# A change to a kernel

A Trainium2 kernel in Tile. Each change is traced through the code before it is run; then its result is given, and at the end why.

## The inputs

From the reference program:

~~~python
D_MODEL = 2048
BATCH = 1
SEQ = 256
DEPTH = 2
N_MIXERS = 2
NORM_EPS = 1e-6
S5_GROUP = 16
S5_GROUPS = D_MODEL // S5_GROUP
S5_STATE = 64
S5_CHUNK = 1024
HEAD_DIM = 64
N_HEADS = D_MODEL // HEAD_DIM
KV_HEADS = N_HEADS // 8
GROUP = N_HEADS // KV_HEADS
Q_DIM = N_HEADS * HEAD_DIM
KV_DIM = KV_HEADS * HEAD_DIM
QKV_DIM = Q_DIM + 2 * KV_DIM
WINDOW = 128
ATTN_BLOCK = 128
D_FF = ((8 * D_MODEL // 3 + 255) // 256) * 256
kernel_name = "hybrid_s5_swa_sink_alibi_swiglu"
_drawn_inputs = setup_inputs
def setup_inputs(seed: int = 0) -> dict:
    key = jax.random.key(seed)
    ks = jax.random.split(key, 20)
    n_a = (DEPTH + 1) // 2
    n_b = DEPTH // 2
    nrm = jax.random.normal
    f32 = jnp.float32
    x = nrm(ks[0], (BATCH, SEQ, D_MODEL), f32)
    norm_mix = 1.0 + 0.02 * nrm(ks[1], (DEPTH, D_MODEL), f32)
    s5_a_re = -0.5 * jnp.exp(0.05 * nrm(ks[2], (n_a, S5_GROUPS, S5_STATE), f32))
    s5_a_im = math.pi * jnp.arange(S5_STATE, dtype=f32)[None, None, :] + 0.02 * nrm(ks[3], (n_a, S5_GROUPS, S5_STATE), f32)
    s5_log_step = jax.random.uniform(ks[4], (n_a, S5_GROUPS), f32, minval=math.log(1e-3), maxval=math.log(1e-1))
    s5_b_re = nrm(ks[5], (n_a, S5_GROUPS, S5_STATE, S5_GROUP), f32) * (2 * S5_GROUP) ** -0.5
    s5_b_im = nrm(ks[6], (n_a, S5_GROUPS, S5_STATE, S5_GROUP), f32) * (2 * S5_GROUP) ** -0.5
    s5_c_re = nrm(ks[7], (n_a, S5_GROUPS, S5_GROUP, S5_STATE), f32) * S5_STATE ** -0.5
    s5_c_im = nrm(ks[8], (n_a, S5_GROUPS, S5_GROUP, S5_STATE), f32) * S5_STATE ** -0.5
    s5_d = nrm(ks[9], (n_a, D_MODEL), f32)
    s5_w_glu = nrm(ks[10], (n_a, D_MODEL, 2 * D_MODEL), f32) * D_MODEL ** -0.5
    attn_w_qkv = nrm(ks[11], (n_b, D_MODEL, QKV_DIM), f32) * D_MODEL ** -0.5
    attn_b_qkv = 0.02 * nrm(ks[12], (n_b, QKV_DIM), f32)
    attn_sinks = 0.5 * nrm(ks[13], (n_b, N_HEADS), f32)
    attn_w_o = nrm(ks[14], (n_b, Q_DIM, D_MODEL), f32) * Q_DIM ** -0.5
    norm_ffn = 1.0 + 0.02 * nrm(ks[15], (DEPTH, D_MODEL), f32)
    ffn_w_gate = nrm(ks[16], (DEPTH, D_MODEL, D_FF), f32) * D_MODEL ** -0.5
    ffn_w_up = nrm(ks[17], (DEPTH, D_MODEL, D_FF), f32) * D_MODEL ** -0.5
    ffn_w_down = nrm(ks[18], (DEPTH, D_FF, D_MODEL), f32) * D_FF ** -0.5
    norm_final = 1.0 + 0.02 * nrm(ks[19], (D_MODEL,), f32)
    return {"x": x, "norm_mix": norm_mix, "s5_a_re": s5_a_re, "s5_a_im": s5_a_im,
            "s5_log_step": s5_log_step, "s5_b_re": s5_b_re, "s5_b_im": s5_b_im,
            "s5_c_re": s5_c_re, "s5_c_im": s5_c_im, "s5_d": s5_d, "s5_w_glu": s5_w_glu,
            "attn_w_qkv": attn_w_qkv, "attn_b_qkv": attn_b_qkv, "attn_sinks": attn_sinks,
            "attn_w_o": attn_w_o, "norm_ffn": norm_ffn, "ffn_w_gate": ffn_w_gate,
            "ffn_w_up": ffn_w_up, "ffn_w_down": ffn_w_down, "norm_final": norm_final}
def setup_inputs(seed=0):
    import zlib
    import numpy as np
    out = dict(_drawn_inputs(seed))
    spreads = {}
    factors = {'norm_mix': 4.409,
     's5_a_re': 8.0,
     'attn_b_qkv': 3.699,
     'norm_ffn': 2.814,
     'norm_final': 2.913}
    for name, (base, spread) in spreads.items():
        noise = np.random.default_rng([zlib.crc32(name.encode()), seed]).standard_normal(out[name].shape)
        drawn = base * np.exp(spread * noise) if base else spread * noise
        out[name] = __import__('jax').numpy.asarray(drawn.astype(out[name].dtype))
    for name, factor in factors.items():
        out[name] = (out[name] * factor).astype(out[name].dtype)
    return out
~~~

## The kernel

This version passes the check below. Parts that the changes do not touch are left out, as marked.

~~~python
from contextlib import ExitStack
from functools import partial
import concourse.bass as bass
import concourse.tile as tile
from concourse import mybir
from concourse._compat import with_exitstack
from concourse.masks import make_identity
F32 = mybir.dt.float32
F32R = mybir.dt.float32r
I32 = mybir.dt.int32
AF = mybir.ActivationFunctionType
ALU = mybir.AluOpType
AX = mybir.AxisListType
PSUM = bass.MemoryType.PSUM
P = 128
D = 2048
T = 256
KT = D // P
NCH = D // 512
EPS = 1e-6
FF = 5632
FFC = FF // 512
PAIR_ORDER = (0, 1, 2, 3, 5, 4, 6, 7)
EARLY_SEVEN = ((0, 4), (0, 2, 6))
SEVEN = (0, 2, 3, 4, 6)
G = 128
NS = 64
GC = 16
EARLY = 4
LEAD = 20
L = 4
NK = T // L
PAIRS = G // 2
HEADS = 32
HD = 64
WIN = 128
NEG = -1.0e30
MAGIC = 12582912.0
SIN_C = (-1.66666666e-01, 8.33333097e-03, -1.98408609e-04, 2.75252571e-06, -2.38889893e-08)
COS_C = (-0.5, 4.16666665e-02, -1.38888842e-03, 2.48010396e-05, -2.75246582e-07, 1.99073248e-09)
EXP_C = (1.0, 0.5, 0.16666415, 0.04166635, 0.00837516, 0.00139411)
def bc(ap, axis, n):
    v = ap.unsqueeze(axis)
    shape = list(v.shape)
    shape[axis] = n
    return v.to_broadcast(shape)
@with_exitstack
def kernel_body(
    ctx: ExitStack,
    tc: tile.TileContext,
    x, norm_mix, a_re, a_im, log_step, b_re, b_im, c_re, c_im, d_skip, w_glu,
    w_qkv, b_qkv, sinks, w_o, norm_ffn, w_gate, w_up, w_down, norm_final, out,
):
    nc = tc.nc
    V, S, PL, PE = nc.vector, nc.scalar, nc.gpsimd, nc.tensor
    uid = [0]
    def nm(s):
        uid[0] += 1
        return f"{s}_{uid[0]}"
    x = x[0]
    out = out[0]
    cp = ctx.enter_context(tc.tile_pool(name="cp", bufs=1))
    pp = ctx.enter_context(tc.tile_pool(name="pp", bufs=4))
    wq = ctx.enter_context(tc.tile_pool(name="wq", bufs=2))
    ps = ctx.enter_context(tc.tile_pool(name="ps", bufs=8, space=PSUM))
    def bank(shape, name="ps"):
        return ps.tile(shape, F32, tag="ps", name=nm(name))
    def turned_tile(name):
        return pp.tile([P, 2, 4, T], F32R, tag="b8", name=nm(name))
    def normed_tile(name):
        return wp.tile([P, 2, 4, T], F32R, tag="xt", name=nm(name), bufs=4)
    class Weights:
        def __init__(self):
            self.src, self.raw, self.hl = [], [], []
            self.third = None
            self.pool = None
            self.used = 0
            self.limit = 0
            self.wide = None
        def add(self, *aps, seven=False, wide=False):
            self.src.append((aps, seven, wide))
        def load(self, upto):
            while len(self.raw) < min(upto, len(self.src)):
                i = len(self.raw)
                aps = self.src[i][0]
                if self.src[i][2] and i % 4 > 1 and self.pool:
                    t = self.pool.tile([P, 4, 512], F32, tag="rx", name=nm("rx"), bufs=2)
                else:
                    t = pp.tile([P, 4, 512], F32, tag="raw", name=nm("raw"), bufs=2)
                v = t.rearrange("p (k s) n -> p s k n", s=len(aps))
                for s, ap in enumerate(aps):
                    nc.sync.dma_start(v[:, s], ap.rearrange("(a p) n -> p a n", p=P))
                self.raw.append(t)
        def place(self, i):
            if i in (1, 4):
                return self.third()
            pool, n = (wp, 1) if i % 3 == 1 else (wq, 2)
            return pool.tile([P, 2, 4, 512], F32R, tag="w", name=nm("w"), bufs=n)
        def high(self, i, keep=lambda ins: ins):
            self.load(i + 1)
            w = self.place(i)
            keep(S.activation(w[:, 0], self.raw[i], AF.Copy))
            self.hl.append((w[:, 0], w[:, 1]))
        def low(self, i, keep=lambda ins: ins, e=V):
            hi, lo = self.hl[i]
            keep(e.tensor_tensor(lo, self.raw[i], hi.bitcast(F32), op=ALU.subtract))
        def sevenths(self, i):
# ... lines 108 to 110 left out
            d = self.pool.tile([P, 2, 3, 512], F32R, tag="sd", name=nm("sd"), bufs=1)
            f = self.pool.tile([P, 4, 512], F32, tag="sf", name=nm("sf"), bufs=1)
# ... lines 113 to 121 left out
        def split(self, upto):
            while len(self.hl) < min(upto, len(self.src)):
                i = len(self.hl)
                if self.src[i][1]:
                    self.sevenths(i)
                else:
                    keep = tc.keep_in_program_order if i and self.src[i - 1][1] else lambda ins: ins
                    self.high(i, keep)
                    self.low(i, keep)
        def next(self):
            i = self.used
            self.used += 1
            self.split(min(i + 3, self.limit))
            n = 7 if self.src[min(i + 6, len(self.src) - 1)][2] else 5
            self.load(i + n)
            return self.hl[i]
    W = Weights()
    G_ORDER = [(0, half, q) for qs in ((0, 2), (1, 3)) for half in range(2) for q in qs]
    G_ORDER += [(c, half, q) for c in range(1, NCH) for half in range(2) for q in range(4)]
    for c, half, q in G_ORDER:
        W.add(w_glu[0, 512 * q : 512 * (q + 1), D * half + 512 * c : D * half + 512 * (c + 1)])
    TWO_ORDER = [(n, q) for n in (0, 1) for q in range(3)] + [(0, 3), (1, 3)]
    def sevens(c):
        return EARLY_SEVEN[c] if c < len(EARLY_SEVEN) else SEVEN
    def add_ffn(i):
        def gu(c):
            for p in PAIR_ORDER:
                W.add(*(w[i, 256 * p : 256 * (p + 1), 512 * c : 512 * (c + 1)] for w in (w_up, w_gate)),
                      seven=p in sevens(c), wide=True)
        def down(c):
            for n in range(NCH):
                W.add(w_down[i, 512 * c : 512 * (c + 1), 512 * n : 512 * (n + 1)], wide=True)
        ffn_order(gu, down)
    def ffn_order(gu, down):
        for c in range(FFC):
            gu(c)
            if c > 0:
                down(c - 1)
        down(FFC - 1)
    add_ffn(0)
    for c, q in [((4, 0)[n], q) for n, q in TWO_ORDER] + [(c, q) for c in (1, 2, 3) for q in range(4)]:
        W.add(w_qkv[0, 512 * q : 512 * (q + 1), 512 * c : 512 * (c + 1)])
    O_ORDER = [(n, q) for qs in ((0, 1), (2,), (3,)) for n in (0, 1) for q in qs]
    O_ORDER += [(n, q) for n in (2, 3) for q in range(4)]
    for n, q in O_ORDER:
        W.add(w_o[0, 512 * q : 512 * (q + 1), 512 * n : 512 * (n + 1)])
    add_ffn(1)
    ident = cp.tile([P, P], F32, name="ident")
    make_identity(nc, ident)
    gcol = cp.tile([P, 3, KT], F32, name="gcol")
    cp.tile([P, 16], F32, name="pad")
    left = []
    slots = []
    def s5(early_piece):
        st = ExitStack()
        with st:
            sp = st.enter_context(tc.tile_pool(name="s5", bufs=1))
            pin = tc.keep_in_program_order
            class Ordered:
                def __init__(self, e):
                    self.e, self.on = e, True
                def __getattr__(self, op):
                    f = getattr(self.e, op)
                    return (lambda *a, **k: pin(f(*a, **k))) if self.on else f
            V, S, PL, PE = (Ordered(e) for e in (nc.vector, nc.scalar, nc.gpsimd, nc.tensor))
            def big(shape, name):
                return sp.tile(shape, F32, tag="b8", name=nm(name), bufs=5)
            def lent(shape, name):
                return pp.tile(shape, F32, tag="b8", name=nm(name))
            def rows(g2):
                return slice(g2 * NS, (g2 + 1) * NS)
            Vt = [sp.tile([P, NK, 2, 32], F32, tag=f"V{hf}", name=f"V{hf}") for hf in range(2)]
            W.third = lambda: sp.tile([P, 2, 4, 512], F32R, tag="V0", name=nm("w3"))
            U = sp.tile([P, 4, 16, NK], F32, name="U")
            early = ExitStack()
            ep = early.enter_context(tc.tile_pool(name="s5early", bufs=1))
            are = sp.tile([G, NS], F32, name="are")
            aim = sp.tile([G, NS], F32, name="aim")
            ls = ep.tile([G, 1], F32, name="ls")
            nrow = ep.tile([2, D // 2], F32, name="nrow")
            Bn = ep.tile([G, 3, NS, GC], F32, name="Bn")
            Cn = pp.tile([G, GC, 2, NS], F32, tag="raw", name="Cn", bufs=2)
            xk = wq.tile([P, L, D // 2], F32, tag="w", name="xk", bufs=2)
            xs = wq.tile([P, 2, 16, 2, L, GC], F32, tag="w", name="xs", bufs=2)
# ... lines 206 to 214 left out
            drow = sp.tile([PAIRS, 32], F32, name="drow")
            nc.sync.dma_start(drow, d_skip[0].rearrange("(a b) -> a b", b=32))
            grow = sp.tile([3 * KT, P], F32, name="grow")
            for i, v in enumerate((norm_ffn[0], norm_mix[1], norm_ffn[1])):
                nc.sync.dma_start(grow[i * KT : (i + 1) * KT], v.rearrange("(a p) -> a p", p=P))
            nc.sync.dma_start(Cn[:, :, 0], c_re[0])
            nc.sync.dma_start(Cn[:, :, 1], c_im[0])
            one = sp.tile([P, NK], F32, name="one")
            V.memset(one, 1.0)
            warm = sp.tile([P, 2], F32, name="warm")
            S.activation(warm[:, 0:1], one[:, 0:1], AF.Sqrt)
            sgn = sp.tile([P, 2], F32, name="sgn")
# ... lines 227 to 229 left out
            both = sp.tile([P, NK, 2], F32, name="both")
            for i in range(2):
                V.tensor_tensor(both[:, :, i], ident[:, 0::2], ident[:, 1::2], op=ALU.add)
            sel = sp.tile([2, NK, 2], F32, name="sel")
# ... lines 234 to 236 left out
            shift = sp.tile([P, 3, 2, L, GC], F32, name="shift")
# ... lines 238 to 244 left out
            drows = sp.tile([PAIRS, 2, L, GC], F32, name="drows")
            PL.memset(drows, 0.0)
            S.copy(Bn[:, 2], Bn[:, 0])
            gb = [bank([P, 512], "gb") for _ in range(2)]
            for hf in range(2):
                PE.matmul(gb[hf], sel.rearrange("p k h -> p (k h)"), nrow[:, 512 * hf : 512 * hf + 512],
                          start=True, stop=True)
            V.on = False
            n_small = [0]
            def small(shape, dt=F32):
                n_small[0] += 1
                return ep.tile(shape, dt, name=f"sm{n_small[0]}")
# ... lines 257 to 274 left out
            den, iv, v = (sp.tile(sh, F32, name=f"den{i}") for i in range(3))
            def one_over_square():
                pin(V.tensor_tensor(den, are, are, op=ALU.mult))
                pin(V.tensor_tensor(v, aim, aim, op=ALU.mult))
                V.tensor_tensor(den, den, v, op=ALU.add)
                V.reciprocal(iv, den)
# ... lines 281 to 300 left out
            LP = sp.tile([G, L, 2, NS], F32, name="LP")
# ... lines 302 to 304 left out
            def cmul(o, a, b, n):
                br = bc(b[:, 0, 0], 1, n)
                bi = bc(b[:, 0, 1], 1, n)
                t = ep.tile([G, 2, NS], F32, tag="cm", name=nm("cm"), bufs=2)[:, :n]
                u = ep.tile([G, 2, NS], F32, tag="cm", name=nm("cm"), bufs=2)[:, :n]
                V.tensor_tensor(o[:, :, 0], a[:, :, 0], br, op=ALU.mult)
                V.tensor_tensor(t, a[:, :, 1], bi, op=ALU.mult)
                V.tensor_tensor(o[:, :, 1], a[:, :, 1], br, op=ALU.mult)
                V.tensor_tensor(u, a[:, :, 0], bi, op=ALU.mult)
                V.tensor_tensor(o[:, :, 0], o[:, :, 0], t, op=ALU.subtract)
                V.tensor_tensor(o[:, :, 1], o[:, :, 1], u, op=ALU.add)
            cmul(LP[:, 1:2], LP[:, 0:1], LP[:, 0:1], 1)
            cmul(LP[:, 2:4], LP[:, 0:2], LP[:, 1:2], 2)
            q_ = sp.tile([G, 2, NS], F32, name="q_")
            nr, t, u, w = (sp.tile(sh, F32, name=f"q{i}") for i in range(4))
            V.on = True
            V.tensor_scalar(nr, LP[:, 0, 0], -1.0, None, ALU.add)
            PL.tensor_tensor(u, LP[:, 0, 1], aim, op=ALU.mult)
# ... lines 323 to 329 left out
            ssq = sp.tile([P, L], F32, name="ssq")
            def squares(j):
                S.activation(U[:, j].rearrange("p a k -> p (a k)"), xk[:, j], AF.Square, accum_out=ssq[:, j : j + 1])
            B1, B2 = big([P, G, GC], "B1"), big([P, G, GC], "B2")
            def turned_b(o, i, evict):
                f = 0 if o is B1 else 1
                b = Bn[:, f : f + 2].rearrange("p r s c -> p (r s) c")
                pt = bank([P, 4, G])
                for c in range(4):
                    PE.transpose(pt[:, c], b[:, :, 4 * i + c], ident)
                evict(o[:, :, 4 * i : 4 * i + 4], pt.rearrange("p c g -> p g c"))
            def negated(o, v):
                S.activation(o, v, AF.Copy, scale=sgn[:, 1:2])
# ... lines 343 to 353 left out
            LR, LI = bank([P, 3, G], "LR"), bank([P, 3, G], "LI")
# ... lines 355 to 363 left out
            LRs = sp.tile([P, 3, G], F32, name="LRs")
            S.copy(LRs, LR)
            X = [lent([P, 16, 2, L, GC], "X") for _ in range(4)]
            def of_groups(ap, t):
                return ap.rearrange("p (h f) c -> p h f c", h=2)[:, :, 16 * t : 16 * t + 16]
            def power(ap, t, j):
                return bc(ap[:, 2 - j].rearrange("p (h f) -> p h f", h=2)[:, :, 16 * t : 16 * t + 16], 3, GC)
            def last_token(t):
                S.copy(X[t][:, :, :, 3].rearrange("p (h a) g c -> p h (a g) c", h=2), of_groups(B1, t))
            tmps = []
            def real_parts(t):
                tmps.append(big([P, 3, 2, 16, GC], "tmp"))
                for j in (2, 1, 0):
                    PL.tensor_tensor(tmps[t][:, j], power(LRs, t, j), of_groups(B1, t), op=ALU.mult)
            pas = {}
            def imag(t, j):
                pas[t, j] = bank([P, 2, 16, GC], "pa")
                V.tensor_tensor(pas[t, j], power(LI, t, j), of_groups(B2, t), op=ALU.mult)
            def token(t, j):
                V.tensor_tensor(X[t][:, :, :, j].rearrange("p a g c -> p (a g) c"),
                                pas[t, j].rearrange("p h f c -> p (h f) c"),
                                tmps[t][:, j].rearrange("p h f c -> p (h f) c"), op=ALU.add)
# ... lines 386 to 388 left out
            LPT = sp.tile([P, L, 2, PAIRS], F32, name="LPT")
# ... lines 390 to 396 left out
            r0, rv2, ry2 = (sp.tile([P, L], F32, name=f"r{i}") for i in range(3))
# ... lines 398 to 406 left out
            def scaled(hf, j, t=None):
                a = slice(0, 32) if t is None else slice(16 * t, 16 * t + 16)
                v, w = (o.rearrange("p (a c) -> p a c", c=GC)[:, a]
                        for o in (xk[:, j, 512 * hf : 512 * hf + 512], gb[hf]))
                V.scalar_tensor_tensor(xs[:, hf, :, :, j].rearrange("p a g c -> p (a g) c")[:, a],
                                       v, r0[:, j : j + 1], w, ALU.mult, ALU.mult)
# ... lines 413 to 419 left out
            def tokens(t, b):
                pu = bank([P, 4, NK, 2], "pu")
                for i in range(4):
                    PE.transpose(
                        pu[:, i].rearrange("p k h -> p (k h)"),
                        xs[:, t // 2, 8 * (t % 2) + 4 * b + i].rearrange("p g j c -> p (g j c)"), ident,
                    )
                S.copy(
                    U[:, t].rearrange("p (h a) k -> p h a k", h=2)[:, :, 4 * b : 4 * b + 4],
                    pu.rearrange("p a k h -> p h a k"),
                )
# ... lines 431 to 434 left out
            lp = st.enter_context(tc.tile_pool(name="s5late", bufs=1))
            xt = {}
            def turned_x(t, b):
                px = bank([P, 4, P], "px")
                for i in range(4):
                    PE.transpose(px[:, i], X[t][:, 4 * b + i].rearrange("p g j c -> p (g j c)"), ident)
                xt[t, b] = lp.tile([P, 4, 2, NS], F32, tag="xt", name=nm("xt"), bufs=4)
                S.copy(xt[t, b].rearrange("p a r s -> p a (r s)"), px)
            pvs = {}
            def added(t, b):
                pv = pvs[t, b] = bank([P, 2, 4, NK], "pv")
                for i in range(4):
                    for ri in range(2):
                        for g2 in range(2):
                            r = rows(g2)
                            PE.matmul(pv[r, ri, i], xt[t, b][r, i, ri], U[r, t, 4 * b + i], start=True, stop=True)
            def kept(t, b, copy):
                p0 = 16 * (b // 2) + 8 * (t % 2) + 4 * (b % 2)
                copy(Vt[t // 2][:, 1:, :, p0 : p0 + 4], pvs[t, b].rearrange("p r a k -> p k r a")[:, : NK - 1])
            scan = []
            def scan_tables(hf):
                scan.append(bank([P, 2, 2, 2, 32], "scan"))
                re, im = (LPT[:, 3, ri].rearrange("p (h f a) -> p f h a", h=2, f=2)[:, hf] for ri in range(2))
                for o, v, f in ((0, re, 1.0), (1, re, 1.0), (2, im, 1.0), (3, im, -1.0)):
                    S.mul(scan[hf][:, 0, o // 2, o % 2].rearrange("p (h a) -> p h a", h=2), v, f)
# ... lines 460 to 475 left out
            def lead(n):
                for i in range(n):
                    step(0)
# ... lines 479 to 481 left out
            def imag_and_tokens(t):
                for j in (2, 1):
                    imag(t, j)
                for j in (2, 1):
                    token(t, j)
                imag(t, 0)
                token(t, 0)
# ... lines 489 to 519 left out
            idm = sp.tile([P, GC], F32, name="idm")
# ... lines 521 to 564 left out
            dcol = lp.tile([P, PAIRS], F32, name="dcol")
            S.copy(dcol, pc)
            dd = lp.tile([P, PAIRS, GC], F32, name="dd")
# ... lines 568 to 593 left out
            def first_states(q):
# ... lines 595 to 598 left out
                for ri, l0, l1, op in ((0, lr, li, ALU.add), (1, li, lr, ALU.subtract)):
                    tmp = lp.tile([P, 16, L, GC], F32, tag="tmpT", name=nm("tmpT"))
# ... lines 601 to 622 left out
            def kernels(pks, keep=lambda ins: ins):
                ks = []
                for pk in pks:
                    k = lp.tile([P, 16, GC], F32, tag="k", name=nm("k"), bufs=4)
# ... lines 627 to 637 left out
            M = {}
            def at(pair):
                return pair % 32 // 16, pair % 16 // 8, pair // 32 * 8 + pair % 8
            py = {}
            def own_tokens(q):
                py[q] = [bank([P, 2, 4, L * GC], "py") for _ in range(2)]
                for mm in range(2):
                    for i in range(4):
                        for h in range(2):
                            hf, t2, a = at(16 * q + 8 * mm + 4 * h + i)
                            for g2 in range(2):
                                r = rows(g2)
                                PE.matmul(py[q][g2][h * NK : (h + 1) * NK, mm, i], U[r, 2 * hf + t2, a],
                                          M[hf][r, t2, a].rearrange("p j c -> p (j c)"),
                                          start=mm == 0 and i == 0, stop=False)
            St = {}
            def copied(q, k0, k1):
                a = q // 2 * 16
                return S.copy(St[q][:, :, :, k0:k1], Vt[q % 2][:, k0:k1, :, a : a + 16].rearrange("p k r a -> p r a k"))
            gt = {}
            def outputs(q, mms=(0, 1), keep=lambda ins: ins):
                for mm in mms:
                    for i in range(4):
                        for ri in range(2):
                            for h in range(2):
                                place = 8 * mm + 4 * h + i
                                for g2 in range(2):
                                    r = rows(g2)
                                    keep(PE.matmul(py[q][g2][h * NK : (h + 1) * NK, mm, i], St[q][r, ri, place],
                                                   Tt[q][r, place, ri].rearrange("p j c -> p (j c)"),
                                                   start=False, stop=mm == 1 and i == 3 and ri == 1))
                                    keep = lambda ins: ins
            def activated(q, mm):
                y = lp.tile([P, L, 4, 2, GC], F32, tag="xt", name=nm("y"), bufs=4)
                for g2 in range(2):
                    S.activation(y[:, :, :, g2].rearrange("p j a c -> p a j c"),
                                 py[q][g2][:, mm].rearrange("p a (j c) -> p a j c", j=L), AF.Gelu_apprx_tanh)
                return y
            def turned(m, y, keep):
                pt = bank([P, L, 2, NK], "pt")
                for j in range(L):
                    PE.transpose(pt[:, j].rearrange("p h k -> p (h k)"), y[:, j].rearrange("p a g c -> p (a g c)"),
                                 ident)
                if m // 2 not in gt:
                    gt[m // 2] = turned_tile("gt")
                a0 = 2 * (m % 2)
                hi, lo = (gt[m // 2][:, i, a0 : a0 + 2].rearrange("p h (k j) -> p h k j", j=L) for i in range(2))
                v = pt.rearrange("p j h k -> p h k j")
                keep(S.copy(hi, v))
                keep(V.tensor_tensor(lo, v, hi.bitcast(F32), op=ALU.subtract))
            def split_outputs(q, ys):
                for mm in range(2):
                    turned(2 * q + mm, ys[mm], pin)
            def end(a, b, between=lambda: None):
                outputs(a)
                ya = [activated(a, mm) for mm in range(2)]
                between()
                outputs(b, (0,))
                split_outputs(a, ya)
                outputs(b, (1,), pin)
                yb = [activated(b, mm) for mm in range(2)]
                return lambda: split_outputs(b, yb)
# ... lines 700 to 705 left out
            st0 = wq.tile([P, 2, 2, 16, NK], F32, tag="w", name="St0", bufs=2)
            St[0], St[2] = st0[:, 0], st0[:, 1]
            cuts = [0, 28, 52, 60, NK]
            def copies(qs, k1):
                for q in qs:
                    pin(copied(q, cuts[cuts.index(k1) - 1], k1))
# ... lines 712 to 722 left out
            def more(n):
                for i in range(min(n, NK - 1 - reached[1])):
                    step(1, keep=pin)
            rest = cuts[1:]
            def copies_so_far():
                while rest and rest[0] <= reached[1] + 1:
                    copies((1, 3), rest.pop(0))
# ... lines 730 to 754 left out
    def rms_scale(pool, ssq, shape, keep=lambda ins: ins, between=lambda: None):
        v = pool.tile(shape, F32, tag="rv", name=nm("rv"), bufs=2)
        s = pool.tile(shape, F32, tag="rs", name=nm("rs"), bufs=2)
        y = pool.tile(shape, F32, tag="ry", name=nm("ry"), bufs=2)
        t = pool.tile(shape, F32, tag="rt", name=nm("rt"), bufs=2)
# ... lines 760 to 763 left out
        keep(V.tensor_tensor(t, y, y, op=ALU.mult))
        keep(V.scalar_tensor_tensor(t, t, -0.5, v, ALU.mult, ALU.mult))
        keep(V.scalar_tensor_tensor(y, t, 1.5, y, ALU.add, ALU.mult))
        return y
    def products(acc, xq, w, a, t, first, last, keep=lambda ins: ins, seeded=False):
        x_ = xq[:, :, a, t * P : (t + 1) * P]
        keep(PE.matmul(acc, x_[:, 0], w[0][:, a], start=first, stop=False, skip_group_check=seeded))
        PE.matmul(acc, x_[:, 0], w[1][:, a], start=False, stop=False, skip_group_check=seeded)
        PE.matmul(acc, x_[:, 1], w[0][:, a], start=False, stop=last, skip_group_check=seeded)
    def piece(acc, xq, first, last, late=None, seeded=False):
        w = W.next()
        for a in range(4):
            keep = lambda ins: ins
            if a == 2 and late:
                late()
                keep = tc.keep_in_program_order
            for t in range(2):
                products(acc[t], xq, w, a, t, first and a == 0, last and a == 3, keep, seeded)
    def linear(xt, n_pieces=None, halves=False):
        n_pieces = n_pieces or len(xt)
        acc = [bank([P, 512], "acc") for _ in range(2)]
        if halves:
            ws = [W.next() for _ in range(n_pieces)]
            for t in range(2):
                for q in range(n_pieces):
                    for a in range(4):
                        products(acc[t], xt[q], ws[q], a, t, q == 0 and a == 0, q == n_pieces - 1 and a == 3)
            return acc
        for q in range(n_pieces):
            piece(acc, xt[q], q == 0, q == n_pieces - 1)
            n = -(-len(left) // max(1, n_pieces - 1 - q))
            for _ in range(n):
                left.pop(0)()
            if slots:
                for f in slots.pop(0):
                    f()
        return acc
    def two_linear(xt):
        accs = [[bank([P, 512], "acc") for _ in range(2)] for _ in range(2)]
        for i, (n, q) in enumerate(TWO_ORDER):
            piece(accs[n], xt[q], q == 0, q == 3)
            for _ in range(-(-len(left) // max(1, 6 - i))):
                left.pop(0)()
        return accs
    def block_tile():
        return wp.tile([P, 4, T], F32, tag="bt", name=nm("bt"), bufs=1)
    dp = ctx.enter_context(tc.tile_pool(name="dp", bufs=2, space=bass.MemoryType.DRAM))
    def through_dram(o, v):
        d = dp.tile([4, P, 384], F32, name=nm("pd"), tag="pd")[:, :, : v.shape[2]]
        for t in range(4):
            nc.gpsimd.dma_start(d[t].rearrange("(q k) e -> k q e", q=4), v[32 * t : 32 * t + 32])
        nc.gpsimd.dma_start(o, d.rearrange("t p e -> p t e"))
    def act_tile():
        return wp.tile([P, 2, 512], F32, tag="act", name=nm("act"), bufs=2)
    def moved(src, land):
        v = block_tile()
        V.transpose(v.rearrange("p a t -> p (a t)").rearrange("p (q t a k) -> p t a q k", q=4, t=2, a=4),
                    src.rearrange("p t (a q k) -> p t a q k", a=4, q=4))
        through_dram(land.rearrange("p t c -> p (t c)").rearrange("p (b e) -> p b e", b=4),
                     v.rearrange("p a t -> p (a t)").rearrange("p (q e) -> p q e", q=4))
        return land.rearrange("p t c -> p (t c)").rearrange("p (b t a k) -> p b t a k", b=4, t=2, a=4)
    class Norm:
        def __init__(self, g, blocks=(), through=()):
            self.g, self.blocks, self.through = g, blocks, through
            ssq = wp.tile([P, 32], F32, tag="ssq", name=nm("ssq"), bufs=2)
            self.ssq = ssq[:, : 2 * NCH].rearrange("p (t n) -> p t n", t=2)
            self.xt, self.late = [None] * NCH, []
        def square(self, n, t, junk):
            S.activation(junk[:, t], h[:, n, t], AF.Square, accum_out=self.ssq[:, t, n : n + 1])
        def chunk(self, n, t):
            if t == 0:
                return
            land = act_tile()
            for t in range(2):
                self.square(n, t, land)
            if n in self.blocks:
                o = normed_tile("xT").rearrange("p i a t -> p (i a t)")
                left.extend([lambda: None] * 2 + [partial(self.forms, n, o, moved(h[:, n], land))])
            else:
                left.extend(self.late)
                o = self.xt[n] = normed_tile("xT")
                lv = moved(h[:, n], land)
                def split():
                    gc = gcol[:, self.g, 4 * n : 4 * n + 4]
                    for a in range(4):
                        S.activation(o[:, 0, a].rearrange("p (t b k) -> p b t k", t=2, b=4), lv[:, :, :, a], AF.Copy,
                                     scale=gc[:, a : a + 1])
                        for t in range(2):
                            hi, lo = (o[:, i, a, t * P : t * P + P].rearrange("p (b k) -> p b k", b=4)
                                      for i in range(2))
                            V.scalar_tensor_tensor(lo, lv[:, :, t, a], gc[:, a : a + 1], hi.bitcast(F32),
                                                   ALU.mult, ALU.subtract)
                self.late = [split]
                if n == NCH - 1:
                    left.extend([lambda: None] * 3 + self.late)
        def forms(self, n, o, v):
            gc = gcol[:, self.g, 4 * n : 4 * n + 4]
            self.xt[n] = []
            for j in range(2):
                part = o[:, 1024 * j : 1024 * j + 1024]
                make = self.sums if 2 * n + j in SEVEN else self.plain
                self.xt[n].append(make(n, j, part, v[:, :, :, 2 * j : 2 * j + 2], gc[:, 2 * j : 2 * j + 2]))
        def sums(self, n, j, o, v, gc):
            g0, g1 = gc[:, 0:1], gc[:, 1:2]
            hi = o.rearrange("p (f t) -> p f t", f=8)
            tag, bufs = ("xo", 1) if j else ("xs", 4)
            lo = W.pool.tile([P, 8, P], F32R, tag=tag, name=nm(tag), bufs=bufs)
            f = W.pool.tile([P, 4, 512], F32, tag="u", name=nm("xf"), bufs=1)
# ... lines 872 to 882 left out
            names = ((0, 0), (1, 0), (1, 1), "s1", "s2", "s3", "s4", (0, 1))
            return {x: (hi[:, i], lo[:, i]) for i, x in enumerate(names)}
        def plain(self, n, j, o, v, gc):
            e, xt = o.rearrange("p (i a t) -> p i a t", i=2, a=2), {}
            for a in range(2):
                g = gc[:, a : a + 1]
                S.activation(e[:, 0, a].rearrange("p (t b k) -> p b t k", t=2, b=4), v[:, :, :, a], AF.Copy, scale=g)
                for t in range(2):
                    eh, el = (e[:, i, a, t * P : (t + 1) * P] for i in range(2))
                    eb = [x.rearrange("p (b k) -> p b k", b=4) for x in (eh, el)]
                    V.scalar_tensor_tensor(eb[1], v[:, :, t, a], g, eb[0].bitcast(F32), ALU.mult, ALU.subtract)
                    xt[a, t] = eh, el
            return xt
        def scale(self):
            s = wp.tile([P, 2], F32, tag="ss", name=nm("ss"), bufs=2)
            V.tensor_reduce(s, self.ssq, AX.X, ALU.add)
            return rms_scale(wp, s, [P, 2])
    class Last(Norm):
        def chunk(self, n, t):
            if n == 0 and t == 0:
                self.w = pp.tile([P, D], F32, tag="b8", name="nf")
                nc.scalar.dma_start(self.w, norm_final.unsqueeze(0).to_broadcast([P, D]))
                warm = wp.tile([P, 1], F32, name="warm")
                tc.keep_in_program_order(S.activation(warm, ident[:, 0:1], AF.Sqrt))
            if t == 0:
                self.junk = act_tile()
            self.square(n, t, self.junk)
            hc = h[:, n, t]
            wc = self.w[:, 512 * n : 512 * n + 512]
            if n < NCH - 1:
                V.tensor_tensor(hc, hc, wc, op=ALU.mult)
                return
            s = wp.tile([P, 1], F32, tag="ss", name=nm("ss"), bufs=2)
            V.tensor_reduce(s, self.ssq[:, t], AX.X, ALU.add)
            r = rms_scale(wp, s, [P, 1])
            rows = slice(t * P, (t + 1) * P)
            a, b = h[:, :2, t], h[:, 2:, t]
            o = out[rows].rearrange("p (n c) -> p n c", n=NCH)
            V.tensor_scalar(a, a, r, None, ALU.mult)
            nc.sync.dma_start(o[:, :2], a)
            S.activation(b[:, 0], b[:, 0], AF.Copy, scale=r)
            V.scalar_tensor_tensor(hc, hc, r, wc, ALU.mult, ALU.mult)
            nc.scalar.dma_start(o[:, 2:], b)
    def glu(norm):
        def load_h(c):
            for t in range(2):
                cs = slice(512 * c, 512 * c + 512)
                tc.keep_in_program_order(nc.sync.dma_start(h[:, c, t], x[t * P : (t + 1) * P, cs]))
        for c in range(NCH):
            left.append(partial(load_h, c))
            if c == 0:
                pa, pb = accs
                for _, half, q in G_ORDER[EARLY:8]:
                    piece(accs[half], gt[q], q == 0, q == 3)
                    if left:
                        left.pop(0)()
            else:
                pa = linear(gt)
                pb = linear(gt)
            act = act_tile()
            for t in range(2):
                hc = h[:, c, t]
                sg = act[:, t]
                S.activation(sg, pb[t], AF.Sigmoid)
                V.tensor_tensor(sg, pa[t], sg, op=ALU.mult)
                V.tensor_tensor(hc, hc, sg, op=ALU.add)
                norm.chunk(c, t)
    def pop_left(pieces):
        for _ in range(-(-len(left) // max(1, pieces))):
            left.pop(0)()
    def swiglu(norm, out_norm):
        ht = {}
        r = [None]
        free = []
        def three(acc, x_, w, first, last):
            PE.matmul(acc, x_[0], w[0], start=first, stop=False)
            PE.matmul(acc, x_[0], w[1], start=False, stop=False)
            PE.matmul(acc, x_[1], w[0], start=False, stop=last)
        M = {"m1": ((0, 0), "b11"), "c11": ((1, 0), "b21"), "c12": ("s4", "b22"), "c21": ((1, 1), "t4"),
             "m5": ("s1", "t1"), "m6": ("s2", "t2"), "m7": ("s3", "t3")}
        SUMS_FIRST = ("m6", "m7", "m5", "c21", "m1", "c11", "c12")
        ORDER = ("m1", "c11", "c12", "m6", "m7", "m5", "c21")
        BANKS = ("m1", "c11", "c12", "m6", "m7", "m5", "c21", "c22")
        FREED = ("m1", "m6", "m7", "m5", "c11", "c12", "c21", "c22")
        def gu(c):
            acc = {m: bank([P, 512], "acc") for m in BANKS}
            begun = set()
            us = []
            sv = sevens(c)
            last = [p for p in PAIR_ORDER if p in sv][-1]
            def to(m):
                first = m not in begun
                begun.add(m)
                return acc[m], first
            def sums():
                u = W.pool.tile([P, 4, 512], F32, tag="u", name=nm("u"), bufs=1)
                us.append(u)
                S.copy(u[:, 0], acc["m1"])
                V.tensor_tensor(u[:, 1], u[:, 0], acc["m6"], op=ALU.add)
                V.tensor_tensor(u[:, 2], u[:, 1], acc["m7"], op=ALU.add)
                V.tensor_tensor(u[:, 3], u[:, 2], acc["m5"], op=ALU.add)
                V.tensor_tensor(u[:, 1], u[:, 1], acc["m5"], op=ALU.add)
            for i, p in enumerate(PAIR_ORDER):
                w = W.next()
                xt = norm.xt[p // 2][p % 2]
                if p in sv:
                    for m in ORDER if i == 0 or PAIR_ORDER[i - 1] not in sv else SUMS_FIRST:
                        a, first = to(m)
                        x_, b = M[m]
                        three(a, xt[x_], w[b], first, m[0] == "m" and p == last)
                else:
                    for k in range(2):
                        for s, t in ((1, 0), (1, 1), (0, 0), (0, 1)):
                            a, first = to(f"c{t + 1}{2 - s}")
                            three(a, xt[k, t], [w[j][:, 2 * k + s] for j in range(2)], first, p == 7 and k == 1)
                if p == last if c > 0 else i == 5:
                    sums()
                pop_left((4 if c == 0 else 7) - i)
            (u,) = us
            if c == 0:
                r[0] = norm.scale()
            sg = act_tile()
            for t, m in enumerate(("c11", "c21")):
                V.tensor_tensor(u[:, 2 * t], u[:, 2 * t], acc[m], op=ALU.add)
                S.activation(sg[:, t], u[:, 2 * t], AF.Silu, scale=r[0][:, t : t + 1])
            for t, m in enumerate(("c12", "c22")):
                g = 1 + 2 * t
                V.tensor_tensor(u[:, g], u[:, g], acc[m], op=ALU.add)
                V.scalar_tensor_tensor(sg[:, t], u[:, g], r[0][:, t : t + 1], sg[:, t], ALU.mult, ALU.mult)
            o = turned_tile("hT")
            ht[c] = o
            free.append([acc[m] for m in FREED])
            def send():
                lv = moved(sg, act_tile())
                def split():
                    for t in range(2):
                        hi, lo = (o[:, i, :, t * P : t * P + P].rearrange("p a (b k) -> p a b k", b=4)
                                  for i in range(2))
                        v = lv[:, :, t].rearrange("p b a k -> p a b k")
                        S.activation(hi, v, AF.Copy)
                        V.tensor_tensor(lo, v, hi.bitcast(F32), op=ALU.subtract)
                left.extend([lambda: None] * 2 + [split])
            left.append(send)
        def seeded(n):
            acc = free[-1][2 * n : 2 * n + 2]
            for t in range(2):
                S.copy(acc[t], h[:, n, t])
            return acc
        def down(c):
            end = c == FFC - 1
            for n in range(NCH):
                acc = seeded(n)
                if end and out_norm.g is None and n == NCH - 1:
                    w = W.next()
                    for t in range(2):
                        for a in range(4):
                            products(acc[t], ht[c], w, a, t, False, a == 3, seeded=True)
                else:
                    piece(acc, ht[c], False, True, seeded=True)
                pop_left(NCH - n)
                for t in range(2):
                    S.copy(h[:, n, t], acc[t])
                    if end:
                        out_norm.chunk(n, t)
        ffn_order(gu, down)
    def attention(norm, out_norm, after):
        with tc.tile_pool(name="at", bufs=1) as ap:
            ji = ap.tile([P, 384], I32, name="ji")
            PL.iota(ji[:, 0:128], pattern=[[1, 128]], base=0, channel_multiplier=-1)
            PL.iota(ji[:, 128:384], pattern=[[1, 256]], base=-WIN, channel_multiplier=-1)
            nd = ap.tile([P, 384], F32, name="nd")
            PL.tensor_copy(nd, ji)
            PL.affine_select(nd[:, 0:128], nd[:, 0:128], pattern=[[-1, 128]], compare_op=ALU.is_ge, fill=NEG,
                             base=0, channel_multiplier=1)
            PL.affine_select(nd[:, 128:384], nd[:, 128:384], pattern=[[-1, 256]], compare_op=ALU.is_ge, fill=NEG,
                             base=WIN, channel_multiplier=1)
            PL.affine_select(nd[:, 128:384], nd[:, 128:384], pattern=[[1, 256]], compare_op=ALU.is_gt, fill=NEG,
                             base=0, channel_multiplier=-1)
            sk = ap.tile([P, HEADS], F32, name="sk")
            nc.gpsimd.dma_start(sk, sinks[0].unsqueeze(0).to_broadcast([P, HEADS]))
            def bias(c):
                b = ap.tile([P, 512], F32, tag="bias", name=nm("bias"))
                nc.sync.dma_start(b, b_qkv[0, 512 * c : 512 * c + 512].unsqueeze(0).to_broadcast([P, 512]))
                return b
# ... lines 1067 to 1069 left out
            r8 = ap.tile([P, 2], F32, name="r8")
            V.tensor_scalar(r8, r, HD ** -0.5, None, ALU.mult)
            kv = ap.tile([P, 2, 512], F32, name="kv")
            for t in range(2):
                V.scalar_tensor_tensor(kv[:, t], acc[t], r[:, t : t + 1], b, ALU.mult, ALU.add)
            kT = ap.tile([P, 4, 2, P], F32, name="kT")
            def turn_k():
                for t in range(2):
                    pt = bank([HD, 4, P], "tr")
                    for c in range(4):
                        PE.transpose(pt[:, c], kv[:, t, HD * c : HD * c + HD], ident)
                    S.copy(kT[:HD, :, t], pt)
                    V.tensor_copy(kT[HD:, :, t], pt)
            turn_k()
            ot = []
            def heads(c, q):
                st = {}
                def turn_q():
                    st["qT"] = ap.tile([P, 4, 2, P], F32, tag="qT", name=nm("qT"), bufs=2)
                    for t in range(2):
                        pt = bank([P, 4, P], "tr")
                        for a in range(4):
                            PE.transpose(pt[:, a], q[:, t, a * P : (a + 1) * P], ident)
                        (S.copy if t else V.tensor_copy)(st["qT"][:, :, t], pt)
                    ot.append(turned_tile("oT"))
                def scores(g4):
                    s = ap.tile([P, 4, 384], F32, tag="sc", name=nm("sc"), bufs=2)
                    cols = ((0, slice(0, 128)), (1, slice(128, 384)))
                    mx = ap.tile([P, 4, 2], F32, tag="mx", name=nm("mx"), bufs=2)
                    for i in range(4):
                        hd = 4 * g4 + i
                        rows = slice((hd % 2) * HD, (hd % 2) * HD + HD)
                        pq = st["qT"][rows, hd // 2]
                        sp_ = bank([P, 384], "at")
                        PE.matmul(sp_[:, 0:128], pq[:, 0], kT[rows, c, 0], start=True, stop=True)
                        PE.matmul(sp_[:, 128:384], pq[:, 1], kT[rows, c].rearrange("p a b -> p (a b)"),
                                  start=True, stop=True)
                        slope = 2.0 ** (-8.0 * (8 * c + hd + 1) / HEADS)
                        V.scalar_tensor_tensor(s[:, i], nd, slope, sp_, ALU.mult, ALU.add)
# ... lines 1109 to 1113 left out
                    es = ap.tile([P, 4, 2], F32, tag="es", name=nm("es"), bufs=2)
                    V.tensor_tensor(es, mx, skb, op=ALU.add)
                    S.activation(es, es, AF.Exp)
                    sm = ap.tile([P, 4, 2], F32, tag="sm", name=nm("sm"), bufs=2)
# ... lines 1118 to 1128 left out
                def moved_s(g4):
                    v = ap.tile([P, 12, P], F32, tag="bs", name=nm("bs"))
                    V.transpose(v.rearrange("p b k -> p (b k)").rearrange("p (q b k) -> p b q k", q=4, k=32),
                                st[g4].rearrange("p i (b q k) -> p (i b) q k", b=3, q=4))
                    pT = ap.tile([P, 4, 384], F32, tag="pT", name=nm("pT"), bufs=2)
                    through_dram(pT, v.rearrange("p b k -> p (b k)").rearrange("p (q e) -> p q e", q=4))
                    pv = pT.rearrange("p t (i b k) -> p i b t k", i=4, b=3)
                    st["pT", g4] = [[pv[:, i, b3] for b3 in range(3)] for i in range(4)]
                def turned_s(g4):
                    pT = ap.tile([P, 4, 384], F32, tag="pT", name=nm("pT"), bufs=2)
                    pv = pT.rearrange("p i (b k) -> p i b k", b=3)
                    for i in range(4):
                        pt = bank([P, 3, P], "tr")
                        for b3 in range(3):
                            PE.transpose(pt[:, b3], st[g4][:, i, b3 * P : (b3 + 1) * P], ident)
                        (S.copy if i % 2 else V.tensor_copy)(pv[:, i], pt)
                    st["pT", g4] = [[pv[:, i, b3] for b3 in range(3)] for i in range(4)]
                def values(g4):
                    v0, v1 = (kv[:, t, 256 + HD * c : 256 + HD * c + HD] for t in range(2))
                    for i2 in range(2):
                        po = bank([P, 2, P], "po")
                        hs = [(po[e * HD : (e + 1) * HD], st["pT", g4][2 * i2 + e]) for e in range(2)]
                        for o, pT in hs:
                            PE.matmul(o[:, 0], v0, pT[0], start=True, stop=True)
                        for o, pT in hs:
                            PE.matmul(o[:, 1], v0, pT[1], start=True, stop=False)
                        for o, pT in hs:
                            PE.matmul(o[:, 1], v1, pT[2], start=False, stop=True)
                        a = 2 * g4 + i2
                        v = po.rearrange("p t q -> p (t q)")
# ... lines 1159 to 1162 left out
            for c in range(4):
                b = bias(c)
                acc = linear(norm.xt) if c else acc0
                tc.keep_in_program_order(S.mul(b, b, HD ** -0.5))
                q = act_tile()
                for t in range(2):
                    V.scalar_tensor_tensor(q[:, t], acc[t], r8[:, t : t + 1], b, ALU.mult, ALU.add)
                turn_q, scores, turned_s, values = heads(c, q)
                turned = [partial(turned_s, g4) for g4 in range(2)] if c == 3 else []
                late = late or [lambda: None] * 2
                slots.append([turn_q, partial(scores, 0)])
# ... lines 1174 to 1177 left out
            slots.extend([turned[1:], late[1:]])
            accs = [[bank([P, 512], "acc") for _ in range(2)] for _ in range(2)]
            for n, q in O_ORDER[:8]:
                piece(accs[n], ot[q], q == 0, q == 3)
                if slots:
                    for f in slots.pop(0):
                        f()
        after()
        for n in range(NCH):
            acc = accs[n] if n < 2 else linear(ot, 4)
            for t in range(2):
                hc = h[:, n, t]
                V.tensor_tensor(hc, hc, acc[t], op=ALU.add)
                out_norm.chunk(n, t)
    accs = []
    def early_piece(gt, half, q, late=None):
        if len(accs) <= half:
            accs.append([bank([P, 512], "acc") for _ in range(2)])
        piece(accs[half], gt[q], q == 0, False, late)
    gt = s5(early_piece)
    W.limit = len(W.src)
    wp = ctx.enter_context(tc.tile_pool(name="wp", bufs=1))
    h = wp.tile([P, NCH, 2, 512], F32, name="h")
    ffn = ExitStack()
    def ffn_pool():
        W.pool = ffn.enter_context(tc.tile_pool(name="ffn", bufs=1))
        W.pool.tile([P, 40], F32, name=nm("pad"))
# ... lines 1205 to 1214 left out
_INS = ["x", "norm_mix", "s5_a_re", "s5_a_im", "s5_log_step", "s5_b_re", "s5_b_im", "s5_c_re", "s5_c_im",
        "s5_d", "s5_w_glu", "attn_w_qkv", "attn_b_qkv", "attn_sinks", "attn_w_o", "norm_ffn",
        "ffn_w_gate", "ffn_w_up", "ffn_w_down", "norm_final"]
_OUTS = [((1, 256, 2048), "float32")]
def kernel(**inputs):
# ... lines 1220 to 1226 left out
    for name in _INS:
        a = _np.ascontiguousarray(inputs[name])
        arrays[f"in_{name}_dram"] = a
        args.append(nc.dram_tensor(f"in_{name}_dram", a.shape, _mybir.dt.from_np(a.dtype), kind="ExternalInput").ap())
    for i, (shape, dtype) in enumerate(_OUTS):
        dt = _mybir.dt.from_np(_np.dtype(dtype))
        args.append(nc.dram_tensor(f"out_{i}_dram", shape, dt, kind="ExternalOutput").ap())
# ... lines 1234 to 1238 left out
~~~

## The check

Each version is built for the chip and then run in the instruction-level simulator with its race detector on. The run must end, and the outputs must be finite and agree with the reference within bounds. A version can fail by a data race, a semaphore race, a deadlock, NaN or inf, wrong values, a read of memory that it has not written, or a refusal by the build. The simulator fills memory that was never written with NaN and refuses most reads of bytes that still belong to an earlier tile. Tile gives a tile its slot at its first write; tiles of one tag take their slots in the order in which the code first writes them, while other ready work may be reordered; a deadlock over slots is found when the kernel is built.

## Change 1, to the kernel above

~~~diff
--- before.py
+++ after.py
@@ -140,6 +140,7 @@
     G_ORDER += [(c, half, q) for c in range(1, NCH) for half in range(2) for q in range(4)]
     for c, half, q in G_ORDER:
         W.add(w_glu[0, 512 * q : 512 * (q + 1), D * half + 512 * c : D * half + 512 * (c + 1)])
+    LAST_ORDER = [(n, c) for c in (FFC - 2, FFC - 1) for n in range(NCH)]
     TWO_ORDER = [(n, q) for n in (0, 1) for q in range(3)] + [(0, 3), (1, 3)]
     def sevens(c):
         return EARLY_SEVEN[c] if c < len(EARLY_SEVEN) else SEVEN
@@ -148,16 +149,21 @@
             for p in PAIR_ORDER:
                 W.add(*(w[i, 256 * p : 256 * (p + 1), 512 * c : 512 * (c + 1)] for w in (w_up, w_gate)),
                       seven=p in sevens(c), wide=True)
+        def part(n, c):
+            W.add(w_down[i, 512 * c : 512 * (c + 1), 512 * n : 512 * (n + 1)], wide=True)
         def down(c):
             for n in range(NCH):
-                W.add(w_down[i, 512 * c : 512 * (c + 1), 512 * n : 512 * (n + 1)], wide=True)
-        ffn_order(gu, down)
-    def ffn_order(gu, down):
+                part(n, c)
+        def last():
+            for n, c in LAST_ORDER:
+                part(n, c)
+        ffn_order(gu, down, last)
+    def ffn_order(gu, down, last):
         for c in range(FFC):
             gu(c)
-            if c > 0:
+            if 0 < c < FFC - 1:
                 down(c - 1)
-        down(FFC - 1)
+        last()
     add_ffn(0)
     for c, q in [((4, 0)[n], q) for n, q in TWO_ORDER] + [(c, q) for c in (1, 2, 3) for q in range(4)]:
         W.add(w_qkv[0, 512 * q : 512 * (q + 1), 512 * c : 512 * (c + 1)])
@@ -1029,22 +1035,31 @@
                 S.copy(acc[t], h[:, n, t])
             return acc
         def down(c):
-            end = c == FFC - 1
             for n in range(NCH):
                 acc = seeded(n)
-                if end and out_norm.g is None and n == NCH - 1:
+                piece(acc, ht[c], False, True, seeded=True)
+                pop_left(NCH - n)
+                for t in range(2):
+                    S.copy(h[:, n, t], acc[t])
+        def add(n, acc):
+            for t in range(2):
+                hc = h[:, n, t]
+                V.tensor_tensor(hc, hc, acc[t], op=ALU.add)
+                out_norm.chunk(n, t)
+        def last():
+            accs = [[bank([P, 512], "acc") for _ in range(2)] for _ in range(NCH)]
+            for i, (n, c) in enumerate(LAST_ORDER):
+                if out_norm.g is None and i == 2 * NCH - 1:
                     w = W.next()
                     for t in range(2):
                         for a in range(4):
-                            products(acc[t], ht[c], w, a, t, False, a == 3, seeded=True)
+                            products(accs[n][t], ht[c], w, a, t, False, a == 3)
                 else:
-                    piece(acc, ht[c], False, True, seeded=True)
-                pop_left(NCH - n)
-                for t in range(2):
-                    S.copy(h[:, n, t], acc[t])
-                    if end:
-                        out_norm.chunk(n, t)
-        ffn_order(gu, down)
+                    piece(accs[n], ht[c], c == FFC - 2, c == FFC - 1)
+                pop_left(NCH - i)
+                if c == FFC - 1:
+                    add(n, accs[n])
+        ffn_order(gu, down, last)
     def attention(norm, out_norm, after):
         with tc.tile_pool(name="at", bufs=1) as ap:
             ji = ap.tile([P, 384], I32, name="ji")
~~~

### Trace

1. The diff, hunk by hunk.
   - Hunk 1 adds `LAST_ORDER`: (n, c) pairs, c outer over 9 and 10 (`FFC` = 5632 // 512 = 11), n inner over 0..3, so 8 pairs.
   - Hunk 2 changes `add_ffn`: a new `part`, a `down` built on it, a new `last`. `ffn_order` takes `last` and calls `down(c - 1)` only for 0 < c < 10. This touches the order of `W.src`, hence tags "raw", "rx" and "w".
   - Hunk 3 changes `swiglu`: `down` loses its end case. New `add` works on `h` with `V.tensor_tensor`. New `last` takes eight "acc" tiles of tag "ps" and does not use `free`.

2. Do weight order and consumption order still agree? `ffn_order` serves both sides.
   - c = 0 gives gu(0); c = 1 gives gu(1), down(0); c = 5 gives gu(5), down(4); c = 9 gives gu(9), down(8); c = 10 gives only gu(10). Then `last()` runs.
   - The registered pieces are (9, n = 0..3), then (10, n = 0..3). The old list ended with down(9), down(10), which is the same sequence, so every index i in `place` (`i % 3`) and `load` (`i % 4`) is unchanged.
   - In `swiglu.last` each of the eight trips calls `W.next()` once, through `piece` or directly at i = 7. The count is 8 on both sides, and all eleven chunks of `ht` are used once: 0..8 in `down`, 9 and 10 in `last`.

3. Names. `gu` has its own local `last = [p for p in PAIR_ORDER ...][-1]`, which is assigned inside `gu` and so does not hide or alter the function `last` in the enclosing scope. `three` and `piece` have parameters of that name. The local `accs` inside `last()` is separate from the outer list that `glu` reads. `LAST_ORDER` is bound before `add_ffn(0)` runs.

4. PSUM space. `ps` has `bufs=8`, and `last` asks for 4 × 2 tiles of [P, 512] F32, 2 KiB each, so 8 banks in all. Can this deadlock?
   - gu(10) holds eight tiles, m1 through c22. Their readers are `sums()` and the closing operations on c11, c21, c12, c22; these depend on gu(10)'s matmuls, `r[0]`, `u` and `act_tile()`, never on a tile of `last`. All eight come free.
   - The first writes of the new tiles come in code order: i = 0 writes accs[0][0], accs[0][1]; i = 1 writes accs[1]; through i = 3, accs[3]. No tile is created earlier and written later than a rival.
   - While all eight are held, does printed code ask for a ninth? `pop_left` runs `send` (a vector transpose, DRAM transfers, activation copies) and the `split` closures, and `chunk` uses `act_tile`, `block_tile` and `normed_tile`. None calls `bank`. The next caller comes after `last` returns, when `add(n, accs[n])` is in the program to free each pair. The wait ends.

5. Accumulation flags.
   - For c = 9, `piece(accs[n], ht[9], True, False)`: in each `acc[t]`, `products` puts start=True on the first matmul at a = 0; the other eleven have start=False and stop=False.
   - For c = 10, `first` is False and `last` True, so stop comes on the third product of a = 3. The direct branch at i = 7 passes False and `a == 3`, which agrees.
   - Groups n = 0..3 and t = 0, 1 are open together, eight at once. The Trainium skill's PSUM page says a first_mm clears the bits of the whole 2 KiB bank on the quadrants it writes, so groups sharing a bank would lose their partial sums. Each acc here fills its own bank, so no start touches another group, and no seed from ScalarE is needed.
   - `seeded` is dropped in the call, so the group check is active; each group has a start before its later matmuls.

6. Is `h` counted exactly once? `down(8)` seeds with h and copies the sum back, so h holds chunks 0..8. `last` starts from zero and `add` does h = h + acc with chunks 9 and 10. No copy of h goes into these banks, so there is no double count. For `add`, the VectorE operands are one SBUF tensor and one PSUM tensor with output in SBUF: at most one PSUM input, which is legal, and fp32 throughout.

7. Is `ht[10]` written before it is read?
   - After gu(10) `left` is [send]; send9 and its split were popped in down(8).
   - i = 0: `pop_left(4)` pops one, running send, which appends two no-ops and `split`. i = 1: ceil(3/3) = 1. i = 2: ceil(2/2) = 1. i = 3: ceil(1/1) = 1, which runs `split`, writing both halves of `ht[10]`.
   - i = 4 is the first reader, `piece(accs[0], ht[10], False, True)`. The writer stands before it in program order, so Tile records the dependency. `ht[9]` was finished a chunk earlier.

8. `pop_left(NCH - i)` for i = 4..7 passes 0, -1, -2, -3. Does it divide by zero or pop from an empty list? `max(1, pieces)` turns all into 1, and the range is len(left), taken once. With an out_norm in the `late` form: chunk(0) adds nothing; chunk(1) adds split0; i = 6 pops it; chunk(2) adds split1; i = 7 pops it; chunk(3) adds split2, three no-ops and split3. The old divisors 3, 2, 1 pop the same items at the same places. The two "act" slots and the single "bt" slot are therefore requested in the old order. For a `forms` norm the pops come sooner, which shortens the life of `land`. The call lines that choose the norms are left out.

9. `Last.chunk`. n = 0, t = 0 allocates `self.w` from tag "b8" (4 slots). Live tiles then are at most ht[7..10]; ht[7]'s last reader, down(7), lies behind, so its slot comes free. `add` puts the sum into `h[:, n, t]` before `square` reads it, and for n < 3 the norm weight is multiplied in afterwards; nothing later in `last` reads the old h[:, n]. At n = 3, t = 0, every h[:, :, 0] and `ssq[:, 0]` is complete. At t = 1 the same holds, since `add` alternates sum and chunk.

10. Bank hazards between engines. VectorE reads accs[n] after its final PE writes to the same tile; Tile tracks that pair. Other matmuls meanwhile go to other banks, since live tiles do not share a bank. Reuse by the later consumer waits for the release after `add`. SBUF gains no tile.

11. Weighing. No fault was met. The riskiest new access is the set of eight accumulation groups open at once across all PSUM banks, with their first writes waiting on gu(10)'s release; `piece(accs[n], ht[c], c == FFC - 2, c == FFC - 1)` with one bank per group closes it, and no printed popped work calls `bank`. A small risk remains in the left-out lines and in scheduling. The forecast is that the version passes.

Verdict before the run: it passes the check (chance of passing: 93 in 100).

### Result

The version passed the check.

## Why change 1 passed

A near version read memory that it had not written, or went out of bounds:

~~~text
RuntimeError: Attempt to read data for sbuf tensor hT_797_7744 (id: 637) accessed memory that's potentially conflicting with
  - hT_605_5990 (line 69, id: 481)
~~~

From that version to this one:

~~~diff
--- before.py
+++ after.py
@@ -141,5 +141,5 @@
     for c, half, q in G_ORDER:
         W.add(w_glu[0, 512 * q : 512 * (q + 1), D * half + 512 * c : D * half + 512 * (c + 1)])
-    LAST_ORDER = [(n, c) for c in (FFC - 2, FFC - 1) for n in (0, 1, 2)] + [(3, FFC - 2), (3, FFC - 1)]
+    LAST_ORDER = [(n, c) for c in (FFC - 2, FFC - 1) for n in range(NCH)]
     TWO_ORDER = [(n, q) for n in (0, 1) for q in range(3)] + [(0, 3), (1, 3)]
     def sevens(c):
@@ -1048,11 +1048,16 @@
                 out_norm.chunk(n, t)
         def last():
-            accs = [[bank([P, 512], "acc") for _ in range(2)] for _ in range(3)]
-            for i, (n, c) in enumerate(LAST_ORDER[:6]):
-                piece(accs[n], ht[c], c == FFC - 2, c == FFC - 1)
-                pop_left(4 - i)
+            accs = [[bank([P, 512], "acc") for _ in range(2)] for _ in range(NCH)]
+            for i, (n, c) in enumerate(LAST_ORDER):
+                if out_norm.g is None and i == 2 * NCH - 1:
+                    w = W.next()
+                    for t in range(2):
+                        for a in range(4):
+                            products(accs[n][t], ht[c], w, a, t, False, a == 3)
+                else:
+                    piece(accs[n], ht[c], c == FFC - 2, c == FFC - 1)
+                pop_left(NCH - i)
                 if c == FFC - 1:
                     add(n, accs[n])
-            add(3, linear([ht[c] for c in (FFC - 2, FFC - 1)], halves=out_norm.g is None))
         ffn_order(gu, down, last)
     def attention(norm, out_norm, after):
~~~

The tight place is `ht[10]`. gu(10) leaves one entry, `send`, in `left`; running it appends two no-ops and `split`, the only writer of that tile. So `split` runs in the fourth `pop_left`.

`LAST_ORDER = [(n, c) for c in (FFC - 2, FFC - 1) for n in range(NCH)]` puts four pieces on `ht[9]` first. With `pop_left(NCH - i)`, divisors 4, 3, 2, 1 take one entry each, so `split` runs after i = 3 and `piece` first reads `ht[10]` at i = 4. The parent had the same protection: four pieces of `down(c - 1)` ran before `down(FFC - 1)`.

The near version ran `for n in (0, 1, 2)`, with the same divisors from `pop_left(4 - i)`. Three pops took `send` and both no-ops; the piece at i = 3 then read `ht[10]` before its `pop_left(1)` ran `split`. Tile gives a slot at first write, so the bytes read still belonged to an earlier tile of tag "b8". The message says so: reading `hT_797_7744` conflicts with `hT_605_5990`. That the former is `ht[10]` is likely; the message gives no chunk. The deciding rule, a write traced before its read, comes from the code and the message.

On a chip. No chip run of this version is shown, and a pass in the simulator leaves that open.

The trace in hindsight. The forecast was right. Step 7 decided it: four pops, with `split` at i = 3 and the first reader of `ht[10]` at i = 4; the recount agrees, and the near version failed exactly where that margin is one piece short. Step 4 lists activation copies under `send`, but they are in `split`; that changes nothing there. Step 11 ranks the eight open accumulation groups as riskiest, while the near run failed on the margin of step 7. The pass settles the eight-bank wait of step 4 and the group flags of step 5 for the checker. Steps 4 and 8 rest partly on left-out lines: lines 872 to 882 of `Norm.sums`, and the lines that choose each norm.

To carry over. When a loop whose trips also pop deferred work is reordered, count the pops up to the closure that writes a tile and check that they end before the trip that first reads that tile.
